# A change to a kernel

A Trainium2 kernel in raw Bass. Each change is traced through the code before it is run; then its result is given, and at the end why.

## The inputs

From the reference program:

~~~python
D_MODEL = 1024
BATCH = 1
SEQ = 512
DEPTH = 2
HEAD_DIM = 64
A_HEADS = 8
A_KV_HEADS = 2
B_HEADS = 8
B_KV_HEADS = 2
IDX_HEADS = 8
IDX_DIM = 64
WINDOW = 128
BLOCK = 128
TOPK_MAX = 256
ROPE_THETA = 10000.0
D_FF = ((-(-8 * D_MODEL // 3)) + 255) // 256 * 256
ALPHA = (2.0 * DEPTH) ** 0.25
BETA = (8.0 * DEPTH) ** -0.25
A_Q = A_HEADS * HEAD_DIM
A_KV = A_KV_HEADS * HEAD_DIM
B_Q = B_HEADS * HEAD_DIM
B_KV = B_KV_HEADS * HEAD_DIM
I_Q = IDX_HEADS * IDX_DIM
I_K = IDX_DIM
I_W = IDX_HEADS
_PIECES = [A_Q, A_KV, A_KV, B_Q, B_KV, B_KV, I_Q, I_K]
SPLITS = [int(v) for v in np.cumsum(_PIECES)]
D_IN = SPLITS[-1] + I_W
kernel_name = "hybrid_swa_sink_dsa_deepnorm_adaln"
_drawn_inputs = setup_inputs
def setup_inputs(seed: int = 0) -> dict:
    key = jax.random.key(seed)
    ks = jax.random.split(key, 20)
    f32 = jnp.float32
    nrm = lambda k, shape, s: jax.random.normal(k, shape, f32) * s
    x = nrm(ks[0], (BATCH, SEQ, D_MODEL), 1.0)
    c = nrm(ks[1], (BATCH, D_MODEL), 1.0)
    offset = jax.random.randint(ks[2], (BATCH, 1), 0, 1024, dtype=jnp.int32)
    positions = offset + jnp.arange(SEQ, dtype=jnp.int32)[None, :]
    w_ada = nrm(ks[3], (DEPTH, D_MODEL, 6 * D_MODEL), 0.5 * D_MODEL ** -0.5)
    b_ada = nrm(ks[4], (DEPTH, 6 * D_MODEL), 0.01)
    col_scale = np.ones((D_IN,), np.float32)
    col_scale[SPLITS[1]:SPLITS[2]] = BETA
    col_scale[SPLITS[4]:SPLITS[5]] = BETA
    w_in = nrm(ks[5], (DEPTH, D_MODEL, D_IN), D_MODEL ** -0.5) * jnp.asarray(col_scale)
    attn_sinks = nrm(ks[6], (DEPTH, A_HEADS), 1.0)
    g_a = 1.0 + nrm(ks[7], (DEPTH, A_Q), 0.02)
    g_b = 1.0 + nrm(ks[8], (DEPTH, B_Q), 0.02)
    w_o = nrm(ks[9], (DEPTH, A_Q + B_Q, D_MODEL), BETA * (A_Q + B_Q) ** -0.5)
    ln1_g = 1.0 + nrm(ks[10], (DEPTH, D_MODEL), 0.02)
    ln1_b = nrm(ks[11], (DEPTH, D_MODEL), 0.02)
    w_gate = nrm(ks[12], (DEPTH, D_MODEL, D_FF), D_MODEL ** -0.5)
    w_up = nrm(ks[13], (DEPTH, D_MODEL, D_FF), D_MODEL ** -0.5)
    w_down = nrm(ks[14], (DEPTH, D_FF, D_MODEL), BETA * D_FF ** -0.5)
    ln2_g = 1.0 + nrm(ks[15], (DEPTH, D_MODEL), 0.02)
    ln2_b = nrm(ks[16], (DEPTH, D_MODEL), 0.02)
    return {"x": x, "c": c, "positions": positions, "w_ada": w_ada, "b_ada": b_ada,
            "w_in": w_in, "attn_sinks": attn_sinks, "g_a": g_a, "g_b": g_b, "w_o": w_o,
            "ln1_g": ln1_g, "ln1_b": ln1_b, "w_gate": w_gate, "w_up": w_up, "w_down": w_down,
            "ln2_g": ln2_g, "ln2_b": ln2_b}
def setup_inputs(seed=0):
    import zlib
    import numpy as np
    out = dict(_drawn_inputs(seed))
    spreads = {}
    factors = {'attn_sinks': 4.013, 'g_a': 6.032, 'g_b': 5.72}
    for name, (base, spread) in spreads.items():
        noise = np.random.default_rng([zlib.crc32(name.encode()), seed]).standard_normal(out[name].shape)
        drawn = base * np.exp(spread * noise) if base else spread * noise
        out[name] = __import__('jax').numpy.asarray(drawn.astype(out[name].dtype))
    for name, factor in factors.items():
        out[name] = (out[name] * factor).astype(out[name].dtype)
    return out
~~~

## The kernel

This version passes the check below. Parts that the changes do not touch are left out, as marked.

~~~python
from contextlib import ExitStack
import numpy as np
import concourse.bass as bass
from concourse import mybir
F32 = mybir.dt.float32
F32R = mybir.dt.float32r
I32 = mybir.dt.int32
ALU = mybir.AluOpType
ACT = mybir.ActivationFunctionType
P = 128
D_MODEL, SEQ, DEPTH = 1024, 512, 2
HD = 64
HEADS = 8
KV_HEADS = 2
PAIRS = HEADS // KV_HEADS
TOPK = min(256, SEQ // 4)
D_FF = ((-(-8 * D_MODEL // 3)) + 255) // 256 * 256
ALPHA = (2.0 * DEPTH) ** 0.25
LN_EPS, RMS_EPS = 1e-5, 1e-6
ROPE_THETA = 10000.0
T = SEQ // P
KD = D_MODEL // P
HALF = D_MODEL // 2
FC = D_FF // P
FG = (12, FC - 12)
PW = 1024
CW = (512, 328, 512, 256, 512)
CK = (2, 2, 2, 4, 2)
CP = tuple(KD // k for k in CK)
C0P = tuple(sum(CP[:c]) for c in range(5))
WO_P = sum(CP)
GU_P = (WO_P + 8, WO_P + 8 + 2 * FG[0] + FG[0])
DN_P = (GU_P[0] + 2 * FG[0], GU_P[1] + 2 * FG[1])
NP = DN_P[1] + FG[1]
RING = 4
assert NP % RING == 0 and NP == 92 and D_MODEL == 1024 and SEQ == 512
PHASES = [(C0P[c], CP[c]) for c in range(5)] + [(WO_P, 4), (WO_P + 4, 4)]
for _g in range(2):
    PHASES += [(DN_P[_g], FG[_g] // 2), (DN_P[_g] + FG[_g] // 2, FG[_g] // 2)]
WO0, WO1, DN00, DN01, DN10, DN11 = range(5, 11)
BANKS = {0: 0, 1: 4, 2: 0, 3: 0, WO0: 0, WO1: 4, DN00: 0, DN01: 4, DN10: 4, DN11: 0}
GU_BANK = (4, 0)
UNITS = [("A", t) for t in range(T)] + [("B", 0), ("B", 1), ("B", 3), ("B", 2)]
IDX_TILES = (3, 2, 1)
WO0_ORDER = (0, 3, 1, 2)
SC_AT = (None, 0, 256, 640)
SC_W = 1152
# ... lines 48 to 53 stand in the diff
LAG_T, LAG_V = 3, 5
LAG_NORM, LAG_ROOT, LAG_SCALE, LAG_Y, LAG_SPLIT = 6, 7, 8, 11, 12
QB_FRONT = 3
QB_STEPS = (None,) * QB_FRONT + (1,) + tuple(4 + 5 * n // 2 for n in range((T - 1) * CP[4]))
ROPE_AT = tuple(QB_STEPS[CP[4] * t + CP[4] - 1] + 2 for t in range(T))
QB_AT = (9, 21, 30, 45)
ASIDE = range(2 * KD + 4, 3 * KD)
WO_AT = (42, 47, 52, 57)
GATE_AT = 63
GAIN_AT = (39, 44, 49, 54, 58, 60, 62, 64)
AFFINE_AT = (4, 8, 18, 28)
EARLY_ROUNDS = 2
INDEX_ROUNDS = 3
ROUNDS_AT = {1: [5 * n // 2 for n in range(TOPK // 8 - EARLY_ROUNDS)],
             2: [8, 12, 16, 19, 24, 26, 29] + [39, 41, 43, 46, 48, 50, 52],
             3: [1 + 13 * n // 4 for n in range(TOPK // 8 - EARLY_ROUNDS - INDEX_ROUNDS)]}
ROUND_TILES = {i: [t for t in IDX_TILES if i in ROUNDS_AT[t]] for i in range(64)}
MASKS_AT = {36: (1,), 41: (3,), 54: (2,)}
SH1, SC1, SH2, SC2, GT1, GT2 = range(6)
ADA_ORDER = ((0, SH1), (0, SC1), (0, SH2), (0, GT1), (0, SC2), (1, SH1), (1, SC1), (1, SH2), (1, SC2),
             (0, GT2), (1, GT1), (1, GT2))
ADA_COLUMNS = 8
SUM_FIRST = ((1, 3, 5, 7), (8, 9, 10))
VECTOR_FIRST = ((0, 2, 4, 6), (11, 12, 13, 14, 15))
MOD_WIDE = (P, 64)
TAKEN = -3.3e38
CUT = -3.1e38
NEG = -1.0e38
def keys_of(unit):
    kind, t = unit
    lo = max(t - 1, 0) * P if kind == "A" else 0
    return lo, (t + 1) * P
def build_trunk(nc, x, c_col, positions, inv_freq, weights, w_ada, b_ada, b_gate, ln_col, ln_row, sinks, g_col, out):
    with ExitStack() as ctx:
        def sb(name, shape, dt=F32, on=ctx):
            return on.enter_context(nc.sbuf_tensor(name, shape, dt))
        def sem(name):
            return ctx.enter_context(nc.semaphore(name))
        bank = [ctx.enter_context(nc.psum_tensor(f"bank{i}", [P, 512], F32)) for i in range(8)]
        w_raw = sb("w_raw", [P, RING, PW])
        w_hi = sb("w_hi", [P, RING, PW], F32R)
        w_lo = sb("w_lo", [P, RING, PW], F32R)
        xs = sb("xs", [P, T, D_MODEL])
        hT_hi = sb("hT_hi", [P, KD, SEQ], F32R)
        hT_lo = sb("hT_lo", [P, KD, SEQ], F32R)
        scratch = sb("scratch", [P, PW])
        ada_w = sb("ada_w", [P, RING, PW])
        ada_acc = sb("ada_acc", [P, 2, PW])
        gt_row = sb("gt_row", [P, D_MODEL])
        g_row = sb("g_row", [P, D_MODEL])
        b_row = sb("b_row", [P, D_MODEL])
        ident = sb("ident", [P, P])
        ones = sb("ones", [P, P])
        band = sb("band", [P, 2 * P])
# ... lines 108 to 180 left out
        proj_evac = sem("proj_evac")
# ... lines 182 to 226 left out
        mod_taken = sem("mod_taken")
# ... lines 228 to 277 left out
        def at_evac(l, c, t):
            return at_chunk(l, c, t) - T
# ... lines 280 to 295 left out
        def s_bank(n):
            return bank[3 + n % 2] if n < QB_FREE else bank[(QB_BANK, 3, 4)[(n - QB_FREE) % 3]]
# ... lines 298 to 356 left out
        def _(pool):
# ... lines 358 to 374 left out
            def rope(l, c, t):
                pool.wait_ge(proj_evac, at_evac(l, c, t))
# ... lines 377 to 383 left out
            def rope_keys(l, t):
                pool.wait_ge(proj_evac, at_evac(l, 3, t))
# ... lines 386 to 509 left out
        def _(pe):
# ... lines 511 to 531 left out
            def reduce_mod(g, b):
                pe.wait_ge(ada_used, ring_place((g + 1) * KD))
                if g == 2:
                    pe.wait_ge(aside_summed, 4)
                for k in range(KD):
                    m = pe.matmul(bank[b][:, k:k + 1], ada_acc[:, g % 2, k * P:(k + 1) * P], ones[:, 0:1],
                                  start=True, stop=True)
                m.then_inc(mod_reduced, 1)
# ... lines 540 to 675 left out
                        if pair == 0 and j == 1:
                            transpose_x(2 * l, T - 1, 4)
            def project(l, c, j0, j1):
                def wait_tile(t):
                    if c == 1:
                        pe.wait_ge(h_scaled_dve, scaled_dve(2 * l, T - 1))
                        pe.wait_ge(h_scaled_act, at_tile(2 * l, T - 1))
                    else:
                        if l == 0:
                            pe.wait_ge(rotated, at_roped(l, 0, t))
                        else:
                            pe.wait_ge(proj_evac, at_evac(l, 0, t))
                accumulate(l, c, j0, j1, hT_hi, hT_lo, CK[c], CW[c], wait_tile)
            def finish_queries(l, t):
                p0, n = PHASES[2]
                rows = slice(t * P, (t + 1) * P)
                for j in range(2, n):
                    if t == 0:
                        wait_piece(l, p0 + j)
                    s = slot(l, p0 + j)
                    for kk in range(CK[2]):
                        k = j * CK[2] + kk
                        cols = slice(kk * CW[2], (kk + 1) * CW[2])
                        m = split_product(bank[BANKS[2] + t][:], hT_hi[:, k, rows], hT_lo[:, k, rows],
                                          w_hi[:, s, cols], w_lo[:, s, cols], False, k == KD - 1)
                    if t == T - 1:
                        m.then_inc(piece_used, 1)
                if t < T - 1:
                    m.then_inc(tile_done, 1)
            def project_keys(l, j, tiles):
                p = PHASES[3][0] + j
                s = slot(l, p)
                for t in tiles:
                    if t == 0:
                        wait_piece(l, p)
                    if j == 0:
                        pe.wait_ge(proj_evac, at_evac(l, 2, t))
                    rows = slice(t * P, (t + 1) * P)
                    for kk in range(CK[3]):
                        k = j * CK[3] + kk
                        cols = slice(kk * CW[3], (kk + 1) * CW[3])
                        m = split_product(bank[BANKS[3] + t][:, 0:CW[3]], hT_hi[:, k, rows], hT_lo[:, k, rows],
                                          w_hi[:, s, cols], w_lo[:, s, cols], k == 0, k == KD - 1)
                    if t == T - 1:
                        m.then_inc(piece_used, 1)
                    elif j == CP[3] - 1:
                        m.then_inc(tile_done, 1)
            def wait_bank2(l, before):
                kind, n = before
                if kind == "y":
                    pe.wait_ge(yT_hi, at_unit(l, n))
                    pe.wait_ge(yT_lo, at_unit(l, n))
                elif kind == "qb":
# ... lines 729 to 736 stand in the diff
                    pe.wait_ge(proj_evac, at_evac(l, 1, t))
                elif c == 2:
                    pe.wait_ge(idx_acc, 24 * (l + 1))
                    if t == T - 1:
                        pe.wait_ge(qk_ready, at_chunk(l, 2, 0))
                else:
                    wait_bank2(l, before)
                for j in range(4):
                    m = pe.transpose(bank[qk_bank(c, t)][:, j * P:(j + 1) * P],
                                     pq[:, (c // 2) % 2, t, j * P:(j + 1) * P], ident[:])
                m.then_inc(qk_transposed, 1)
            def transpose_keys(l, c, t):
                pe.wait_ge(keys_roped, at_roped(l, c, t))
                if t == 0:
                    if c == 1:
                        pe.wait_ge(qk_ready, at_chunk(l, 0, 1))
                    else:
                        pe.wait_ge(proj_evac, at_evac(l, 3, 0))
                for j, b in enumerate((4, 5) if c == 1 else (0,)):
                    m = pe.transpose(bank[b][:, t * P:(t + 1) * P], pk[:, t, j * P:(j + 1) * P], ident[:])
                m.then_inc(qk_transposed, 1)
            def index_scores(l, i, h0, h1):
                t = IDX_TILES[i]
                for h in range(h0, h1):
                    n = 24 * l + 8 * i + h
                    if i == 0 and h < 3:
                        pe.wait_ge(qk_ready, at_chunk(l, 1, 0))
                    elif i == 0 and h == 3:
                        pe.wait_ge(qk_ready, at_chunk(l, 1, T - 1))
                    else:
                        pe.wait_ge(idx_acc, n - 3)
                    g = 64 * (h % 2)
                    pe.matmul(index_bank(h)[:, 0:(t + 1) * P], qT[g:g + HD, 0, h // 2, t * P:(t + 1) * P],
                              kiT[g:g + HD, 0:(t + 1) * P], start=True, stop=True).then_inc(idx_scored, 1)
            def pair_scores(l, u, h):
                t = UNITS[u][1]
                n = 8 * u + h
                pe.wait_ge(masked, at_head(l, u, h) - 2)
                if h == 0:
                    pe.wait_ge(qk_ready, at_chunk(l, 4, t))
                for i in range(2):
                    half = slice(i * HD, (i + 1) * HD)
                    pe.matmul(s_bank(n + i)[:, 0:(t + 1) * P], qT[half, 0, h // 2, t * P:(t + 1) * P],
                              kT[half, 0, i, 0:(t + 1) * P], start=True, stop=True).then_inc(scored, 1)
            def head_scores(l, u, h):
                kind, t = UNITS[u]
                lo, hi = keys_of(UNITS[u])
                n = 8 * u + h
                if n < 2:
                    pe.wait_ge(qk_ready, at_chunk(l, 3, T - 1))
                    pe.wait_ge(proj_evac, at_evac(l, 3, T - 1))
                else:
# ... lines 789 to 794 stand in the diff
                    pe.wait_ge(keys_zeroed, 2 * (l + 1))
                a = int(kind == "A")
                pe.matmul(s_bank(n)[:, 0:hi - lo], qT[:, a, h // 2, t * P:(t + 1) * P],
                          kT[:, a, h % 2, lo:hi], start=True, stop=True).then_inc(scored, 1)
            def transpose_p(l, u, h):
                lo, hi = keys_of(UNITS[u])
                pe.wait_ge(probs, at_head(l, u, h))
                if before := back(u, h, 2):
                    wait_pT(pe, l, *before)
                n = 8 * u + h
                for b in range((hi - lo) // P):
                    m = pe.transpose(bank[6 + h % 2][:, b * P:(b + 1) * P],
                                     prob[:, n % P_RING, b * P:(b + 1) * P], ident[:])
                m.then_inc(p_transposed, 1)
            def head_values(l, u, h):
                kind, t = UNITS[u]
                lo, hi = keys_of(UNITS[u])
                wait_pT(pe, l, u, h)
                if h == 0:
                    if u >= 2:
                        pe.wait_ge(y_ready, at_unit(l, u - 2))
                    else:
                        pe.wait_ge(proj_evac, at_evac(l, 3, T - 1))
                v = v_a if kind == "A" else v_b
                g = 64 * (h % 2)
                nb = (hi - lo) // P
                w = P if h < HEADS - 1 else HD
                for b in range(nb):
                    m = pe.matmul(bank[u % 2][:, h * HD:h * HD + w], pT[:, h % PT_RING, b * P:(b + 1) * P],
                                  v[:, lo // P + b, g:g + w], start=b == 0, stop=b == nb - 1)
                m.then_inc(av_done, 1)
            def transpose_y(l, u, before):
                pe.wait_ge(y_ready, at_unit(l, u))
                wait_bank2(l, before)
                for j in range(4):
                    m = pe.transpose(bank[2][:, j * P:(j + 1) * P], y[:, u % 2, j * P:(j + 1) * P], ident[:])
                m.then_inc(y_transposed, 1)
            def project_qb(l, t, j):
                p = PHASES[4][0] + j
                if t == 0:
                    wait_piece(l, p)
                if j == 0 and t > 0:
                    pe.wait_ge(proj_evac, at_evac(l, 4, t - 1))
                rows = slice(t * P, (t + 1) * P)
                s = slot(l, p)
                for kk in range(CK[4]):
                    k = j * CK[4] + kk
                    cols = slice(kk * CW[4], (kk + 1) * CW[4])
                    m = split_product(bank[QB_BANK][:], hT_hi[:, k, rows], hT_lo[:, k, rows],
                                      w_hi[:, s, cols], w_lo[:, s, cols], k == 0, k == KD - 1)
                if t == T - 1:
                    m.then_inc(piece_used, 1)
                elif j == CP[4] - 1:
                    m.then_inc(tile_done, 1)
            def out_first(l, t):
                p0, n = PHASES[WO0]
                pe.wait_ge(yT_lo, at_unit(l, UNITS.index(("B", t))))
                if t < 2:
                    pe.wait_ge(y_squared, at_unit(l, 6 + t))
                elif t == 3:
                    pe.wait_ge(masked, at_head(l, 7, 7))
                rows = slice(t * P, (t + 1) * P)
                for j in range(n):
                    if t == WO0_ORDER[0]:
                        wait_piece(l, p0 + j)
                    s = slot(l, p0 + j)
                    for kk in range(2):
                        k = 2 * j + kk
                        cols = slice(kk * 512, (kk + 1) * 512)
                        m = split_product(bank[t][:], hT_hi[:, k, rows], hT_lo[:, k, rows],
                                          w_hi[:, s, cols], w_lo[:, s, cols], k == 0, k == KD - 1)
                    if t == WO0_ORDER[-1]:
                        m.then_inc(piece_used, 1)
                if t != WO0_ORDER[-1]:
                    m.then_inc(tile_done, 1)
# ... lines 870 to 875 stand in the diff
                        pair_scores(l, i // 8, i % 8)
                    if 0 <= i - LAG_T < 64:
                        transpose_p(l, (i - LAG_T) // 8, (i - LAG_T) % 8)
                    if i in QB_STEPS:
                        project_qb(l, QB_STEPS.index(i) // CP[4], QB_STEPS.index(i) % CP[4])
                    if 0 <= i - LAG_V < 64:
                        head_values(l, (i - LAG_V) // 8, (i - LAG_V) % 8)
                    if i == 64 + LAG_V:
                        pe.wait_ge(masked, at_head(l, 7, 7))
                        spread_gate(l, 0, 4)
                    if i - 64 - LAG_V in (0, 1):
                        out_first(l, WO0_ORDER[i - 64 - LAG_V])
                    if i in QB_AT:
                        transpose_q(l, 4, QB_AT.index(i), in_bank2)
                        in_bank2 = ("qb", QB_AT.index(i))
                    if (i - LAG_Y) % 8 == 7 and i > LAG_Y:
                        transpose_y(l, (i - LAG_Y) // 8, in_bank2)
                        in_bank2 = ("y", (i - LAG_Y) // 8)
            def gate_up(l, g):
                s0 = slot(l, GU_P[g])
                b0 = GU_BANK[g]
                def first_product(j, half):
                    cols = slice(half * 256, (half + 1) * 256)
                    dst = bank[b0 + j][:, cols]
                    s = (s0 + j) % RING
                    def product_of(w_part, h_part, first=False, last=False):
                        for k in range(KD):
                            m = pe.matmul(dst, w_part[:, s, k * P:(k + 1) * P], h_part[:, k, cols],
                                          start=first and k == 0, stop=last and k == KD - 1)
                        return m
                    if half == 0:
                        pe.wait_ge(gate_read if j % 2 == 0 else gu_ready, gu_before(l, g) + j // 2 + 1)
                        pe.wait_ge(z_done, at_z(l, WO1, j))
                        pe.wait_ge(hi_ready, converted(l, GU_P[g] + j))
                    if j == 0:
                        pe.wait_ge(h_hi, at_tile(2 * l + 1, 2 * half + 1))
                    product_of(w_hi, hT_hi, first=True)
                    if j == 0:
                        pe.wait_ge(lo_ready, converted(l, GU_P[g]))
                        product_of(w_lo, hT_hi)
                        pe.wait_ge(h_lo, at_tile(2 * l + 1, 2 * half + 1))
                        return product_of(w_hi, hT_lo, last=True)
                    product_of(w_hi, hT_lo)
                    pe.wait_ge(lo_ready, converted(l, GU_P[g] + j))
                    return product_of(w_lo, hT_hi, last=True)
                def wait_turn(j, i):
                    pe.wait_ge(hi_ready, i * 4 + converted(l, GU_P[g] + j))
                    pe.wait_ge(lo_ready, i * 4 + converted(l, GU_P[g] + j))
                    pe.wait_ge(gate_read if j % 2 == 0 else gu_ready, i * 2 + (gu_before(l, g) + j // 2 + 1))
                def product(j, cols):
                    s = (s0 + j) % RING
                    for k in range(KD):
                        w = slice(k * P, (k + 1) * P)
# ... lines 929 to 955 left out
            def down(l, g, half):
# ... lines 957 to 961 left out
                def wait_tile(t):
                    if q == DN00 and t == 0:
                        pe.wait_ge(h_scaled_dve, scaled_dve(2 * l + 1, T - 1))
                        pe.wait_ge(h_scaled_act, at_tile(2 * l + 1, T - 1))
                        pe.wait_ge(z_done, at_z(l, WO0, T - 1))
                    elif q == DN00 and t == T - 1:
                        pe.wait_ge(mod_taken, ADA_COLUMNS)
                    elif q in (DN01, DN11) and t == 0:
                        pe.wait_ge(gt_taken, 2 * l + 2)
                        pe.wait_ge(gu_ready, gu_before(l, g) + FG[g] + 2)
                        pe.wait_ge(gate_read, gu_before(l, g) + FG[g] + 2)
                    elif q == DN10:
                        pe.wait_ge(z_done, at_z(l, DN01, t))
                if q == DN00:
                    accumulate(l, q, 0, 2, gu_hi, gu_lo, 2, 512, wait_tile, wait_rows)
                    pe.wait_ge(gu_ready, gu_before(l, g) + FG[g] + 2)
                    pe.wait_ge(gate_read, gu_before(l, g) + FG[g] + 2)
                    spread_gate(l, 1, 4)
                if not last:
                    accumulate(l, q, 2 if q == DN00 else 0, PHASES[q][1], gu_hi, gu_lo, 2, 512, wait_tile, wait_rows)
                    return
                accumulate(l, q, 0, PHASES[q][1] - 4, gu_hi, gu_lo, 2, 512, wait_tile)
                for t in range(T):
                    finish_tile(l, q, t, gu_hi, gu_lo, wait_tile)
                    if l + 1 < DEPTH and t > 0:
                        transpose_x(2 * l + 2, t - 1, 4)
            pe.wait_ge(consts, 4)
            pe.wait_ge(ada_scaled, 2)
            keep_clock(11)
            first_mod(0, True, True)
            first_mod(0, False, False)
            keep_clock(6)
            first_mod(1, False, True)
            first_mod(1, True, False)
            pe.wait_ge(rope_table, 2)
            transpose_x(0, 0, 4)
            pe.wait_ge(mod_taken, 2)
            transpose_x(0, 1, 4)
            for l in range(DEPTH):
                project_first(l)
                project(l, 1, 0, 4)
                project(l, 2, 0, 1)
                for t in range(T):
                    transpose_q(l, 0, t)
                project(l, 2, 1, 2)
                for t in range(T):
                    transpose_keys(l, 1, t)
                for t in range(T):
                    index_scores(l, t // 2, 4 * (t % 2), 4 * (t % 2) + 4)
                    finish_queries(l, t)
                index_scores(l, 2, 0, 4)
                project_keys(l, 0, (0, 1))
                index_scores(l, 2, 4, 8)
                project_keys(l, 0, (2, 3))
                project_keys(l, 1, range(T))
                for t in range(T):
# ... lines 1018 to 1026 stand in the diff
                attention(l)
                def wait_wo1(t):
                    if t == 0:
                        pe.wait_ge(gt_taken, 2 * l + 1)
                        pe.wait_ge(masked, at_head(l, 7, 7))
                        wait_pT(pe, l, 7, 6)
                        wait_pT(pe, l, 7, 7)
                    if l == 0 and t == 3:
                        pe.wait_ge(mod_taken, 4)
                out_first(l, WO0_ORDER[2])
                pe.wait_ge(masked, at_head(l, 7, 7))
                wait_pT(pe, l, 7, 6)
                wait_pT(pe, l, 7, 7)
                out_first(l, WO0_ORDER[3])
                if l == 0:
                    reduce_mod(4, 7)
                for t in range(T):
                    finish_tile(l, WO1, t, hT_hi, hT_lo, wait_wo1)
                    if t == 0:
                        pe.wait_ge(z_done, at_z(l, WO0, T - 1))
                    else:
                        transpose_x(2 * l + 1, t - 1, 0)
                for g in range(2):
                    gate_up(l, g)
                    down(l, g, 0)
                    down(l, g, 1)
        @block.scalar
        def _(act):
            conv = [0]
            def convert(l, upto):
                while conv[0] < min(l * NP + upto, DEPTH * NP):
                    p = conv[0]
                    if WO_P <= p % NP < WO_P + 8:
                        act.wait_ge(weight_gained, 8 * l + p % NP - WO_P + 1)
                    else:
                        act.wait_ge(raw_in[p % RING], 16 * (p // RING + 1))
                    act.wait_ge(piece_used, p + 1)
                    nc.scalar.activation(w_hi[:, p % RING, :], w_raw[:, p % RING, :], ACT.Copy).then_inc(hi_ready, 1)
                    conv[0] += 1
            def build_h(stage, t, b0, upto):
                act.wait_ge(coef_ready, stage + 1)
                act.wait_ge(x_transposed, at_tile(stage, t))
                parts_free(act, stage, t)
                if t == 0 and stage % 2 == 1:
                    act.wait_ge(yT_lo, at_unit(stage // 2, 7))
                    act.wait_ge(gt_taken, 2 * (stage // 2) + 1)
                elif t == 0 and stage > 0:
                    act.wait_ge(gt_taken, stage)
                for k in range(dve_chunks(stage, t), KD):
                    m = nc.scalar.activation(h_part(stage, t)[:, k * P:(k + 1) * P],
                                             bank[b0 + 2 * (t % 2) + k // 4][:, (k % 4) * P:(k % 4 + 1) * P],
                                             ACT.Identity, scale=hcoef[:, stage, 0, k:k + 1],
                                             bias=hcoef[:, stage, 1, k:k + 1])
                m.then_inc(h_scaled_act, 1)
# ... lines 1081 to 1086 left out
            def evacuate(l, c, t):
                wait_phase(act, l, c, t)
                src = bank[QB_BANK if c == 4 else BANKS[c] + t]
                if c in (0, 2, 4):
# ... lines 1091 to 1096 left out
                    nc.scalar.activation(pq[:, (c // 2) % 2, t, :], src[:], ACT.Copy).then_inc(proj_evac, 1)
                elif c == 1:
# ... lines 1099 to 1105 left out
                    nc.scalar.activation(wi[:, t, :], src[:, HD + 2 * P:HD + 2 * P + HEADS], ACT.Copy,
                                         scale=HEADS ** -0.5 * HD ** -0.5).then_inc(proj_evac, 1)
                else:
# ... lines 1109 to 1111 left out
                    nc.scalar.activation(v_a[:, t, P:P + HD], src[:, P:P + HD], ACT.Copy).then_inc(proj_evac, 1)
# ... lines 1113 to 1286 left out
        def _(dve):
# ... lines 1288 to 1343 left out
            def take_mod(g, b):
                dve.wait_ge(mod_reduced, columns_to(g))
                if g == 0:
                    for k in (0, 4):
                        m = nc.vector.tensor_tensor(mod[:, g, k:k + 4], bank[2 + k // 4][:, 0:4 * P:P],
                                                    modb[:, g, k:k + 4], ALU.add)
                else:
                    sums = bank[b][:, 0:64 * KD:64] if g == 1 else bank[b][:, 0:KD]
                    m = nc.vector.tensor_tensor(mod[:, g, :], sums, modb[:, g, :], ALU.add)
                m.then_inc(mod_taken, 1)
                dve.wait_ge(mod_taken, columns_to(g))
# ... lines 1355 to 1388 left out
            def rope(l, c, t):
                dve.wait_ge(proj_evac, at_evac(l, c, t))
# ... lines 1391 to 1567 left out
                    if t == 2:
                        convert_next(4)
                    split_h(stage, t)
            def affine(stage, t):
                dve.wait_ge(row_in, 32 * stage)
                dve.wait_ge(x_transposed, at_tile(stage, t))
                step(nc.vector.tensor_tensor(xs[:, t, :], xs[:, t, :], g_row[:], ALU.mult))
                nc.vector.tensor_tensor(xs[:, t, :], xs[:, t, :], b_row[:], ALU.add).then_inc(affine_done, 1)
                dve.wait_ge(affine_done, at_tile(stage - 1, t))
            def rope_tables():
                two_pi = 2.0 * np.pi
                c1 = np.float32(np.round(two_pi * 2 ** 8) / 2 ** 8)
                c2 = np.float32(np.round((two_pi - float(c1)) * 2 ** 20) / 2 ** 20)
                c3 = np.float32(two_pi - float(c1) - float(c2))
                magic = 1.5 * 2 ** 23
                pos_f = top8[:, 0, 0:T]
                step(nc.vector.tensor_copy(pos_f, angles[:, 0, 32:36].bitcast(I32)))
                ang = angles[:, 0, 64:192]
                for t in range(T):
                    m = nc.vector.tensor_scalar(ang[:, t * 32:(t + 1) * 32], angles[:, 0, 0:32],
                                                pos_f[:, t:t + 1], None, ALU.mult)
                step(m)
                turns = bank[4][:, P:3 * P]
                nc.vector.tensor_scalar(turns[:, 0:128], ang, 1.0 / two_pi, None, ALU.mult)
                step(nc.vector.tensor_scalar(turns[:, 128:256], ang, 1.0 / two_pi, 0.25, ALU.mult, ALU.add))
                step(nc.vector.tensor_scalar(turns, turns, magic, None, ALU.add))
                step(nc.vector.tensor_scalar(turns, turns, -magic, None, ALU.add))
                r = angles[:, 1, 0:256]
                for i in range(2):
                    m = nc.vector.scalar_tensor_tensor(out=r[:, i * 128:(i + 1) * 128],
                                                       in0=turns[:, i * 128:(i + 1) * 128], scalar=-float(c1),
                                                       in1=ang, op0=ALU.mult, op1=ALU.add)
                step(m)
                step(nc.vector.scalar_tensor_tensor(out=r, in0=turns, scalar=-float(c2), in1=r,
                                                    op0=ALU.mult, op1=ALU.add))
                reduced = bank[5][:, 0:2 * P]
                step(nc.vector.scalar_tensor_tensor(out=reduced, in0=turns, scalar=-float(c3), in1=r,
                                                    op0=ALU.mult, op1=ALU.add))
                r = reduced
                step(nc.vector.tensor_scalar(r[:, 128:256], r[:, 128:256], float(np.float32(np.pi / 2)), None,
                                             ALU.add))
                pi = float(np.nextafter(np.float32(np.pi), np.float32(0)))
                nc.vector.tensor_scalar(r, r, pi, -pi, ALU.min, ALU.max).then_inc(rope_angle, 1)
            def rope_signs():
                dve.wait_ge(rope_table, 2)
                s = angles[:, 1, 0:128].rearrange("p (t d) -> p t d", t=T)
                c = angles[:, 1, 128:256].rearrange("p (t d) -> p t d", t=T)
                nc.vector.tensor_scalar(sin_t[:, :, 0:32], s, -1.0, None, ALU.mult)
                nc.vector.tensor_copy(sin_t[:, :, 32:64], s)
                nc.vector.tensor_copy(cos_t[:, :, 0:32], c)
                nc.vector.tensor_copy(cos_t[:, :, 32:64], c).then_inc(tables_ready, 1)
                dve.wait_ge(tables_ready, 1)
            def attention(l):
# ... lines 1621 to 1626 stand in the diff
                        if h == 7 and UNITS[u][0] == "A":
                            sink_difference(l, u)
                    for t in ROUND_TILES.get(i, ()):
                        top_replace(t)
                    for t in MASKS_AT.get(i, ()):
                        top_mask(t)
                    if 0 <= i - LAG_T < 64:
                        u, h = (i - LAG_T) // 8, (i - LAG_T) % 8
                        if on_dve(u, h):
                            copy_p(l, u, h)
                    for lag, part in ((LAG_NORM, norm_y), (LAG_ROOT, ask_root), (LAG_SPLIT, split_y)):
                        if (i - lag) % 8 == 7 and i > lag:
                            part(l, (i - lag) // 8)
                    if i == 64 + LAG_ROOT:
                        take_gate(l, 0, 4)
                        if l == 0:
                            ada_group(4, 0, 4)
                        residual(l, WO0, WO0_ORDER[0], True)
                        if l == 0:
                            ada_group(4, 4, 7)
                conv[0] += 4
            def feed(l, g):
                p0 = GU_P[g]
                f0 = gu_before(l, g)
                s0 = slot(l, p0)
                with_ada = (l, g) == (0, 0)
                def low_half(i, j):
                    s = (s0 + j) % RING
                    dve.wait_ge(hi_ready, i * 4 + converted(l, p0 + j))
                    nc.vector.tensor_tensor(w_lo[:, s, :], w_raw[:, s, :], w_hi[:, s, :].bitcast(F32),
                                            ALU.subtract).then_inc(lo_ready, 1)
                def ada_pieces(i, acc, k0, k1):
                    for k in range(k0, k1):
                        n = 4 * KD + k
                        dve.wait_ge(ada_in[n % RING], i * (16 * KD // RING) + 16 * ring_lap(n))
                        if k == 0:
                            m = nc.vector.tensor_scalar(acc, ada_w[:, n % RING, :], cc[:, 1, 0:1], None, ALU.mult)
                        else:
                            dve.wait_ge(ada_used, i * KD + ring_place(n))
                            m = nc.vector.scalar_tensor_tensor(out=acc, in0=ada_w[:, n % RING, :],
                                                               scalar=cc[:, 1, k:k + 1], in1=acc,
                                                               op0=ALU.mult, op1=ALU.add)
                        m.then_inc(ada_used, 1)
                for i0, i1 in ((0, 1), (1, 5), (5, 6)) if with_ada else ((0, FG[g] // 2),):
                    with dve.Fori(i0, i1) as i:
                        for f in range(2):
                            if with_ada and i0 > 0:
                                ada_pieces(i, ada_acc[:, acc_of(4 + i0), :], 4 * f, 4 * f + 4)
                            low_half(i, 2 * f + 4)
                            dve.wait_ge(piece_used, i * 4 + used(l, p0 + 2 * f + 1))
                            dve.wait_ge(gate_read, i * 2 + (f0 + f + 1 + 2))
                            nc.vector.tensor_tensor(gu[:, f, :], bank[GU_BANK[g] + 2 * f + 1][:], silu_g[:, f, :],
                                                    ALU.mult).then_inc(gu_ready, 1)
# ... lines 1680 to 1686 left out
                        if with_ada and i1 == 5:
                            dve.wait_ge(mod_reduced, i + 4)
                            nc.vector.tensor_tensor(mod[:, bass.ds(i + 4, 1), :],
                                                    bank[3][:, 0:KD].unsqueeze(1),
                                                    modb[:, bass.ds(i + 4, 1), :], ALU.add).then_inc(mod_taken, 1)
                if with_ada:
                    dve.wait_ge(mod_taken, ADA_COLUMNS)
                conv[0] += 4 * (FG[g] // 2)
            nc.vector.sem_inc(gu_ready, 2)
            dve.wait_ge(consts, 4)
            nc.vector.sem_inc(ada_used, 2 * KD)
            dve.wait_ge(rope_table, 1)
            first_vector(0)
            first_vector(1)
            dve.wait_ge(small_in, 16 * 4)
            take_mod(0, 2)
            rope_signs()
            step(nc.vector.tensor_scalar(nsink[:], nsink[:], -1.0, None, ALU.mult))
            take_mod(1, 6)
            h_coefficients(0)
            for t in range(T):
                scale_h(0, t, 4)
                if t == 0:
                    convert(0, 1)
                if t == 1:
                    convert(0, 3)
                split_h(0, t)
                convert(0, (2, 4, 4, 4)[t])
            for l in range(DEPTH):
                convert(l, 4)
                if l == 0:
                    for t in range(2):
                        rope_direct(t)
                    convert(l, C0P[1] + 1)
                    ada_group(2, 0, 2)
                    convert(l, C0P[1] + 2)
                    for t in range(2, T):
                        rope_direct(t)
                    convert(l, C0P[1] + 3)
                    ada_group(2, 2, 4)
                    convert(l, C0P[1] + 4)
                    ada_group(3, 0, 2)
                    convert(l, C0P[2] + 1)
                    ada_group(3, 2, 4)
                convert(l, C0P[2] + 2)
                for t in range(T):
                    rope(l, 1, t)
                convert(l, C0P[3])
                if l == 0:
                    dve.wait_ge(aside_summed, 2)
                    ada_group(3, 4, 8)
                for n in range(6):
                    for h in range(4):
                        add_index_head(l, n // 2, 4 * (n % 2) + h)
                    if n < 2:
                        convert(l, C0P[3] + n + 1)
                    if n >= 6 - INDEX_ROUNDS:
                        top_max(3)
                        top_replace(3)
# ... lines 1746 to 1753 stand in the diff
                    ada_group(4, 7)
                residual(l, WO0, WO0_ORDER[2], True)
                convert(l, WO_P + 8)
                residual(l, WO0, WO0_ORDER[3], True)
                if l == 0:
                    take_mod(4, 7)
                    h_coefficients(1)
                else:
                    h_coefficients(3)
                last_tiles(l, WO1, 0)
                feed(l, 0)
                if l == 0:
                    h_coefficients(2)
                affine(2 * l + 1, 0)
                affine(2 * l + 1, 1)
                convert(l, DN_P[0] + 5)
                take_gate(l, 1, 4)
                for t in range(2, T):
                    affine(2 * l + 1, t)
                    convert(l, DN_P[0] + 4 + t)
                for half in range(2):
                    q = DN00 + half
                    convert(l, PHASES[q][0] + PHASES[q][1] + (3, 2)[half])
                    for t in range(T):
                        residual(l, q, t, True)
                    if (l, half) == (0, 0):
                        ada_group(10)
                convert(l, GU_P[1] + 4)
                feed(l, 1)
                convert(l, DN_P[1] + 5)
                if l == 0:
                    ada_group(11)
                for t in range(T):
                    convert(l, DN_P[1] + 5 + t)
                    residual(l, DN10, t, False)
                convert(l, NP)
                if l + 1 < DEPTH:
                    last_tiles(l, DN11, 4)
                else:
                    for t in range(T):
                        residual(l, DN11, t, False)
                        moments(l, 1, t)
                        output_tile(t)
def weight_pieces(w_in, w_o, w_gate, w_up, w_down):
    a_q, a_k, a_v, b_q, b_k, b_v, i_q, i_k, i_w = np.split(
        w_in, np.cumsum([512, 128, 128, 512, 128, 128, 512, 64]), axis=-1)
    chunks = [i_q, np.concatenate([i_k, b_k, b_v, i_w], -1), paired(a_q, -1),
              np.concatenate([a_k, a_v], -1), paired(b_q, -1)]
    out = np.zeros((DEPTH, NP, P, PW), np.float32)
    w_o = np.concatenate([paired(w_o[:, :512], 1), paired(w_o[:, 512:], 1)], 1)
    for c, w in enumerate(chunks):
        for j in range(CP[c]):
            for kk in range(CK[c]):
# ... lines 1807 to 1845 left out
    before = np.concatenate([np.stack([one, zero])[None], rows[:-1]])
# ... lines 1847 to 1870 left out
~~~

## The check

Each version is built for the chip and then run in the instruction-level simulator with its race detector on. The run must end, and the outputs must be finite and agree with the reference within bounds. A version can fail by a data race, a semaphore race, a deadlock, NaN or inf, wrong values, a read of memory that it has not written, or a refusal by the build. The simulator fills memory that was never written with NaN and refuses most reads of bytes that still belong to an earlier tile. The race detector takes semaphore waits and drains, with what follows from them, as order. Queue order serves between TensorE's matmuls and transposes, except in the row-tile case below; on another engine it does not order a compute instruction's write after an earlier compute instruction's read, whatever the distance. It also counts as data races, when nothing orders them, two engines on one PSUM bank and 32-partition quadrant, reads included; two matmuls from different row tiles of one tiling mode into one bank and quadrant; and two Pool instructions in which different Q7 cores both read or both write the same 16 partitions, the cores being counted from each operand's start partition. A wait on an engine's compute instruction covers its earlier compute instructions. Most reads of SBUF or PSUM bytes last written under another tensor's name are refused, padding included.

## Change 1, to the kernel above

~~~diff
--- before.py
+++ after.py
@@ -48,6 +48,7 @@
 P_RING = 4
 QB_BANK = 5
 QB_FREE = 40
+REDUCE_AT = 36
 PAIRS_FROM = 48
 PT_RING = 4
 DVE_HEADS = (3, 7)
@@ -729,8 +730,6 @@
                     pe.wait_ge(qk_ready, at_chunk(l, 4, n))
                 else:
                     pe.wait_ge(proj_evac, at_evac(l, 3, T - 1))
-                    if l == 0:
-                        pe.wait_ge(mod_taken, 3)
             def transpose_q(l, c, t, before=None):
                 pe.wait_ge(roped, at_roped(l, c, t))
                 if c == 0:
@@ -789,6 +788,8 @@
                     pe.wait_ge(masked, at_head(l, u, h) - (2 if n < QB_FREE else 3))
                 if n == QB_FREE:
                     pe.wait_ge(proj_evac, at_evac(l, 4, T - 1))
+                    if l == 0:
+                        pe.wait_ge(mod_taken, 3)
                 if kind == "B" and h == 0:
                     pe.wait_ge(qk_ready, at_chunk(l, 4, t))
                 if n == 0:
@@ -870,6 +871,9 @@
             def attention(l):
                 in_bank2 = ("chunk", 3)
                 for i in range(64 + LAG_Y):
+                    if i == REDUCE_AT and l == 0:
+                        pe.wait_ge(proj_evac, at_evac(l, 4, T - 1))
+                        reduce_mod(2, QB_BANK)
                     if i < PAIRS_FROM:
                         head_scores(l, i // 8, i % 8)
                     elif i < 64 and i % 2 == 0:
@@ -1018,9 +1022,6 @@
                     transpose_q(l, 2, t)
                 for j in range(2):
                     project_qb(l, 0, j)
-                if l == 0:
-                    pe.wait_ge(proj_evac, at_evac(l, 3, 2))
-                    reduce_mod(2, 2)
                 for t in range(T):
                     transpose_keys(l, 3, t)
                 project_qb(l, 0, 2)
@@ -1621,6 +1622,8 @@
                 for i in range(64 + LAG_SPLIT):
                     for t in ROUND_TILES.get(i, ()):
                         top_max(t)
+                    if i == REDUCE_AT + 2 and l == 0:
+                        take_mod(2, QB_BANK)
                     if i < 64:
                         u, h = i // 8, i % 8
                         mask_scores(l, u, h)
@@ -1746,8 +1749,6 @@
                 convert(l, C0P[4] + 3)
                 top_rounds(0, EARLY_ROUNDS)
                 convert(l, C0P[4] + 4)
-                if l == 0:
-                    take_mod(2, 2)
                 attention(l)
                 residual(l, WO0, WO0_ORDER[1], True)
                 if l == 0:
~~~

### Trace

1. Hunks in order.
   - Adds the constant `REDUCE_AT = 36`.
   - `wait_bank2`: drops the l = 0 wait `mod_taken >= 3`.
   - `head_scores`: at n = 40, l = 0, adds `mod_taken >= 3`.
   - PE `attention`: at i = 36, l = 0, waits for the evacuation of query tile 3 of chunk 4, then runs `reduce_mod(2, QB_BANK)` into bank 5, columns 0 to 7.
   - PE main: drops the wait `at_evac(l, 3, 2)` and `reduce_mod(2, 2)`.
   - DVE `attention`: at i = 38, adds `take_mod(2, QB_BANK)`.
   - DVE main: drops `take_mod(2, 2)`.

2. Who holds bank 5 around step 36? `QB_STEPS` is None three times, 1, then 4, 6, 9, 11, 14, 16, 19, 21, 24, 26, 29, 31. Tile 3 therefore uses steps 24, 26, 29 and 31, and its last product is at i = 31. ACT reads bank 5 in `evacuate`. The new `proj_evac` wait precedes the eight matmuls, so that read is ordered before them. `s_bank(n)` for n = 36 to 39 is bank 3 + n % 2, so 3 or 4. `head_values` uses banks 0 and 1, `transpose_p` 6 and 7, and `transpose_y` 2. Bank 5 is free.

3. When is bank 5 written next? `s_bank(40)` gives `(QB_BANK, 3, 4)[0]`, bank 5. That call takes the else branch and now waits `mod_taken >= 3`. The third increment is `take_mod(2, 5)` reading `bank[b][:, 0:KD]`. The full-width read and the next write are ordered. n = 41 goes to bank 3 (last used by 38) and n = 42 to bank 4 (last used by 39), still under the masked wait with lag 3. Bank 5 returns at 43.

4. Can PE hang at i = 36 on the evacuation? ACT's loop is left out, but `project_qb` at j = 0 waits for the previous tile. Tile 2 ends at 21 and step 24 waits for its evacuation, with scores issued through head 24 and P transposes through 21. Here tile 3 ends at 31, scores are issued through 35 and P transposes through 32. The new wait gives more slack than the repeated pattern: 4 heads past the tile's end against 3. The printed lines show no cycle.

5. Can DVE and PE block each other? DVE at i = 38 waits `mod_reduced >= columns_to(2)`. PE reaches its step 36 needing masks of earlier heads only, through 33 for head 35, plus probabilities through head 32 at the most. DVE has masked 37 before its wait. PE at n = 40 then needs DVE step 38, whose inputs are issued by PE step 36. No cycle.

6. Does the accumulator survive until the later read? `reduce_mod(2)` reads `ada_acc[:, 0, :]`. DVE already ran `ada_group(3, ...)` in full without any wait for the reduction, ahead of the old take, so group 3 must have another half. Group 4 takes half 0 first at i = 64 + 7 = 71, behind `take_mod` at 38 in DVE's order, and `take_mod` waited on the matmuls. The writes of group 2 are covered by the `ada_used` and `aside_summed >= 4` waits inside `reduce_mod`.

7. Do the semaphore counts keep their meaning? The column groups are 0, 1, 2, 4, 5, 6, 7, 8, eight in all as `ADA_COLUMNS` says. Group 2 makes both counts 3, group 4 makes them 4. Order remains 0, 1, 2, 4. `wait_wo1` asks for 4 and comes after `reduce_mod(4, 7)`; `h_coefficients(1)`, which would use SH2, follows both takes. Each semaphore keeps a single incrementing engine in the printed lines.

8. Did removed waits order anything else? `wait_bank2` protected bank 2 from the old reduction, which is gone; its evacuation wait stays. `transpose_keys(l, 3, 0)` has its own wait for bank 0's evacuation, and all its output goes to bank 0. DVE lost an early wait on PE progress, but layer 1 runs the same `attention`, chunk 3 and chunk 4 code with neither reduction nor take, so these shared paths have their own waits.

9. Are the operands legal? The outputs are fp32 single columns in one 2 KiB bank, and TensorE may write PSUM. DVE reads one PSUM input and one SBUF input, `modb`. The Trainium skill's PSUM page says a `first_mm` clears the bank's written-bits over the quadrants touched. No accumulation group is open in bank 5, since tile 3 closed at step 31 and head 40 starts afresh, so nothing is lost.

10. The riskiest access is the new use of bank 5 between ACT's evacuation and head 40's scores. The `at_evac(l, 4, T - 1)` wait closes the front and `mod_taken >= 3` at n = 40 closes the back. ACT's exact evacuation step is unseen, leaving a little risk of a hang. The forecast is a pass.

Verdict before the run: it passes the check (chance of passing: 91 in 100).

### Result

The version passed the check. It also gave the right result on a Trainium2 chip.

## Why change 1 passed

A near version deadlocked:

~~~text
DeadlockException: Deadlock detected!
simulate(): machine quiescent with 17 timeline(s) still parked — deadlock:
  Core 0: PE waits for DVE, DVE waits for PE.
  The program has branches, so an instruction said to be still to come may never run.
  Core 0: PE is stuck at I-1446 (Matmult, kernel.py:746): mod_taken (Sem195) is 2 and must be >= 3. DVE I-8851 (TensorTensor, kernel.py:1355) would add 1, but comes 160 instructions after I-8617, where DVE is stuck; 2 more instructions would add to it.
[cut]
~~~

From that version to this one:

~~~diff
--- before.py
+++ after.py
@@ -731,6 +731,4 @@
                 else:
                     pe.wait_ge(proj_evac, at_evac(l, 3, T - 1))
-                    if l == 0:
-                        pe.wait_ge(mod_taken, 3)
             def transpose_q(l, c, t, before=None):
                 pe.wait_ge(roped, at_roped(l, c, t))
~~~

The fragile place is the first `transpose_q(l, 4, 0, in_bank2)` in `attention`. `in_bank2` starts as `("chunk", 3)` and `QB_AT[0]` is 9, so `wait_bank2` takes its last branch at i = 9. The third `mod_taken` increment needs `reduce_mod(2, QB_BANK)`, which PE itself issues only at i = 36. A wait for 3 at i = 9 would block PE ahead of the work that satisfies it. The passing version keeps only `pe.wait_ge(proj_evac, at_evac(l, 3, T - 1))` there. The wait for 3 stands at n == QB_FREE, four steps after the reduction.

The near version kept the old wait, and its message shows the cycle: PE stuck at a Matmult with `mod_taken` at 2, needing 3. The DVE increment lies 160 instructions beyond where DVE is stuck, likely at a mask whose scores PE has not issued.

The relocated bank is safe too. Tile 3's last product is at i = 31, its evacuation is waited for before the reduction, and head 40, the next writer of bank 5, waits for `mod_taken` 3. The deciding rule, from the code, is that a wait must not precede, on its own queue, the instruction it depends on. The message confirms it.

The trace in hindsight. The forecast was right. Steps 2, 3 and 5 decided it: bank 5 is free from the evacuation of tile 3, whose last product is at i = 31, to head 40, and PE's step 36 feeds DVE's step 38 before n = 40. The recounted steps, banks and lags agree, as does the column count of 8. Step 8 is incomplete: it says the bank 2 protection is no longer needed, but misses that keeping `mod_taken >= 3` at i = 9 would deadlock. Step 4 rests on ACT's left-out loop, step 6 infers the accumulator halves with `acc_of` unprinted, and step 8 leans on layer 1 running the shared path without this reduction. The pass settles the doubt about a hang for this version.

To carry over. When a producer is moved later on an in-order queue, find the first call of every helper on that queue that waits for its result, and check that each such wait now comes after the moved producer.
